# A change to a kernel

A Trainium2 kernel in Tile. Each change is traced through the code before it is run; then its result is given, and at the end why.

## The inputs

From the reference program:

~~~python
D_MODEL = 1024
BATCH = 1
SEQ = 256
DEPTH = 2
GRID_W = 64
CTX_LEN = 256
N_MIXERS = 2
N_A_LAYERS = (DEPTH + N_MIXERS - 1) // N_MIXERS
N_B_LAYERS = DEPTH // N_MIXERS
DN_ALPHA = (2.0 * DEPTH) ** 0.25
DN_BETA = (8.0 * DEPTH) ** -0.25
LN_EPS = 1e-5
CHUNK = 128
ROWS_PER_CHUNK = CHUNK // GRID_W
A_WIDTH = D_MODEL
A_HEADS = 8
A_GROUP = A_WIDTH // A_HEADS
GLA_HEADS = 4
GLA_DK = D_MODEL // 2 // GLA_HEADS
GLA_DV = D_MODEL // GLA_HEADS
GLA_QK = GLA_HEADS * GLA_DK
GLA_V = GLA_HEADS * GLA_DV
GLA_GATE_RANK = 16
GLA_TAU = 16.0
GLA_CHUNK = 64
GLA_IN = 2 * GLA_QK + 2 * GLA_V + 2 * GLA_GATE_RANK
PEER_HEADS = 8
PEER_NKEYS = 128
PEER_EXPERTS = PEER_NKEYS * PEER_NKEYS
PEER_QDIM = 128
PEER_HALF = PEER_QDIM // 2
PEER_TOPK = 16
PEER_BLOCK = 128
CHUNK_2 = 64
PE_DIM = 256
EPS = 1e-6
M_HEADS = 4
M_DK = 256
M_DV = 256
M_QK = M_HEADS * M_DK
M_V = M_HEADS * M_DV
CONV_K = 4
R_HEADS = 4
R_DK = 256
R_DV = 512
R_QK = R_HEADS * R_DK
R_V = R_HEADS * R_DV
def setup_inputs(seed=0):
    out = dict(first_inputs(seed))
    for name, value in second_inputs(seed + 1).items():
        if name != "x":
            out[name + "_2"] = value
    return out
def setup_inputs(seed=0):
    import zlib
    import numpy as np
    out = dict(_drawn_inputs(seed))
    spreads = {}
    factors = {'ctx': 3.191,
     'c_ctx': 4.461,
     'b_mod': 3.118,
     'a_norm_g': 8.0,
     'a_norm_b': 8.0,
     'a_b_s': 22.276,
     'b_w_gate': 2.992,
     'b_gate_bias': 8.0,
     'b_gn_g': 36.356,
     'conv_b_2': 8.0,
     'm_norm_g_2': 3.063,
     'r_norm_g_2': 2.778,
     'b_ff2_2': 3.299,
     'norm3_g_2': 14.737}
    for name, (base, spread) in spreads.items():
        noise = np.random.default_rng([zlib.crc32(name.encode()), seed]).standard_normal(out[name].shape)
        drawn = base * np.exp(spread * noise) if base else spread * noise
        out[name] = __import__('jax').numpy.asarray(drawn.astype(out[name].dtype))
    for name, factor in factors.items():
        out[name] = (out[name] * factor).astype(out[name].dtype)
    return out
~~~

## The kernel

This version passes the check below. Parts that the changes do not touch are left out, as marked.

~~~python
from contextlib import ExitStack
import numpy as np
import concourse.bass as bass
import concourse.tile as tile
import concourse.bacc as bacc
from concourse import mybir
from concourse.bass_utils import run_bass_kernel_spmd
F = mybir.dt.float32
R = mybir.dt.float32r
F16 = mybir.dt.float16
U32 = mybir.dt.uint32
U8 = mybir.dt.uint8
AF = mybir.ActivationFunctionType
OP = mybir.AluOpType
# ... lines 15 to 17 left out
LN_EPS = 1e-5
# ... lines 19 to 34 left out
NIL = Nil()
def drain(gen):
    for _ in gen:
        pass
# ... lines 39 to 42 left out
    for _ in range(n):
# ... lines 44 to 46 left out
def braid(main, n_main, side, n_side):
    done = 0.0
    for _ in main:
        done += n_side / max(n_main, 1)
        while done >= 1.0:
            done -= next(side, None) or 1.0
        yield
    for _ in side:
        yield
class Body:
    def __init__(self, nc, tc, sb, ps, dram, order):
        self.nc, self.tc, self.sb, self.pp, self.dram = nc, tc, sb, ps, dram
        self.order = order
        self.dry = order is None
# ... lines 61 to 64 left out
        self.mm, self.tr = nc.tensor.matmul, nc.tensor.transpose
        self.tick, self.due = 0, []
        self.look = 1
    def t(self, shape, dt=F, tag="", bufs=1):
        if self.dry:
            return NIL
        self.uid += 1
        return self.sb.tile(shape, dt, tag=tag, name=f"{tag}_{self.uid}", bufs=bufs)
    def p(self, shape, tag):
        if self.dry:
            return NIL
        self.uid += 1
        return self.pp.tile(shape, F, tag=tag, name=f"{tag}_{self.uid}", bufs={"acc": 4, "u": 2, "s": 2}[tag])
    def r4(self):
        return self.t([128, 1024], F, "r4", 3)
    def r2(self):
        return self.t([128, 512], F, "k2", 2)
    def r1(self):
        return self.t([128, 256], F, "k1", 6)
    def slot(self, shape, dt=F):
        return self.t(shape, dt, "H", 4)
    def act(self, out, in_, f=AF.Copy, **k):
        self.nc.scalar.activation(out, in_, f, **k)
    def row(self, name, off, n=1024, tile_=None):
        r = self.r4() if tile_ is None else tile_
        if not self.dry:
            a = self.dram[name]
            self.nc.sync.dma_start(r[:, :n], bass.AP(tensor=a.tensor, offset=a.offset + off, ap=[[0, 128], [1, n]]))
        return r
    def later(self, fn, n=1, low=False):
        if not self.dry:
            self.due.append((self.tick + n, low, fn))
# ... lines 97 to 102 left out
    def fill(self, upto):
# ... lines 104 to 106 left out
        while True:
            while self.n_dma < len(o) and self.live < 4:
                nm, j, _ = o[self.n_dma]
# ... lines 110 to 127 left out
    def W(self, name, i, split=True, grow=True):
        if self.dry:
            self.asked.append((name, i, split))
            return (NIL, NIL) if split else NIL
        assert self.order[self.cur] == (name, i, split)
        self.fill(self.look + 1 if grow else 1)
        if split:
            self.ahead -= 1
        else:
            self.live -= 1
        self.tick += 1
        self.settle(False)
        got = self.ready.pop(self.cur)
        self.cur += 1
        return got
    def mm_b(self, ps, w, x, n=128, cols=slice(None)):
        (wh, wl), (xh, xl) = w, x
        for k in range(8):
            a, b = wh[:, k * n:(k + 1) * n], wl[:, k * n:(k + 1) * n]
            self.mm(ps, a, xh[:, k, cols], start=k == 0, stop=False)
            self.mm(ps, a, xl[:, k, cols], start=False, stop=False)
            self.mm(ps, b, xh[:, k, cols], start=False, stop=k == 7)
    def mm_t(self, ps, w, xh, xl, t, start, stop, ds=(0, 1)):
# ... lines 151 to 159 left out
    def mm_a(self, ps, w, xh, xl, start, stop, cols=False):
# ... lines 161 to 163 left out
    def accs(self):
        return [[self.p([128, 512], "acc") for _ in range(2)] for _ in range(2)]
    def gemm_a(self, name, first, x, kd=8, ps=None, cols=False):
        for k in range(kd):
            w = self.W(name, first + k)
            ps = self.accs() if ps is None else ps
            self.mm_a(ps, w, x[0][:, k, :], x[1][:, k, :], k == 0, k == kd - 1, cols and k == kd - 1)
            yield
        self.out = ps
    def run_a(self, *a, **k):
        drain(self.gemm_a(*a, **k))
        return self.out
    def xt(self, src, dst, scale=None, shift=None, nk=8, off=0, tag="s"):
        v = self.nc.vector
        pend = []
        for j in range(nk // 2):
# ... lines 180 to 196 left out
            if scale is not None:
                y = self.t([128, 2, 256], F, "k2", 2)
                sc, sh = scale(2 * j), shift(2 * j)
                v.tensor_scalar(y[:, 0], ps[:, 0], sc, sh, op0=OP.mult, op1=OP.add)
                sc, sh = scale(2 * j + 1), shift(2 * j + 1)
                self.act(y[:, 1], ps[:, 1], AF.Identity, bias=sh, scale=sc)
            self.act(h, y)
            pend = [lambda l=l, y=y, h=h: v.tensor_sub(l, y, h.bitcast(F))]
            yield
        for f in pend:
            f()
    def xt_tiles(self):
        return self.t([128, 8, 256], R, "xth"), self.t([128, 8, 256], R, "xtl")
    def rstd(self, out, var, eps, n=1):
        self.nc.vector.tensor_scalar(out, var, eps, None, op0=OP.add)
        self.nc.gpsimd.tensor_tensor(out, out, self.mhalf if n == 1 else self.mhalf4, op=OP.pow)
    def norm(self, x, n=1024):
        v = self.nc.vector
        nb = max(1, n // 512)
        st, mv = self.t([128, 2, 6], F, "st", 2), self.t([128, 2], F, "mv", 2)
        for j in range(nb):
            v.bn_stats(st[:, j], x[:, j * (n // nb):(j + 1) * (n // nb)])
        v.bn_aggr(mv, st[:, :nb])
        r = self.t([128, 1], F, "rs", 2)
        self.rstd(r, mv[:, 1:2], LN_EPS)
        v.tensor_scalar(x, x, mv[:, 0:1], r, op0=OP.subtract, op1=OP.mult)
    def row_of(self, i, j, s):
        r = self.r4()
        for d in range(2):
            ps = self.p([128, 512], "s")
            for k in range(4):
                src = self.mT[:, i, j, 4 * d + k, s:s + 1]
                self.mm(ps[:, k * 128:(k + 1) * 128], src.to_broadcast([128, 128]), self.ident, start=True, stop=True)
            self.act(r[:, d * 512:(d + 1) * 512], ps)
        return r
# ... lines 232 to 234 left out
        self.col = self.t([128, self.n_col], F, "col")
        self.cT = self.t([128, 8, 32], F, "cT")
        self.nc.vector.memset(self.cT, 0.0)
        self.xl, self.xc = self.t([128, 2, 1024], F, "xl"), self.t([128, 2, 1024], F, "xc")
# ... lines 239 to 243 left out
        self.ident = self.cst[:, 0:128]
        self.upper = self.cst[:, 128:256]
# ... lines 246 to 254 left out
        self.mhalf4 = self.t([128, 4], F, "mhalf")
        self.nc.vector.memset(self.mhalf4, -0.5)
        self.mhalf = self.mhalf4[:, 0:1]
    def c(self, name, a=0, n=None):
        o, w = COLS[name]
        n = w - a if n is None else n
        return self.col[:, o + a:o + a + n]
# ... lines 262 to 265 left out
    def mods(self, i, j, tag="s"):
        v = self.nc.vector
        ps = self.p([128, 256], tag)
        bias = self.k1()
# ... lines 270 to 276 left out
        row = self.k1()
# ... lines 278 to 290 left out
    def fold(self, i, j, ln, s):
        f = self.t([128, 2, 8], F, "fold", 2)
        v = self.nc.vector
        sc, sh = self.mT[:, i, j + 1, :, s], self.mT[:, i, j, :, s]
        g, b = self.c("lngT", ln * 8, 8), self.c("lnbT", ln * 8, 8)
        v.tensor_mul(f[:, 0], g, sc)
        v.tensor_mul(f[:, 1], b, sc)
        v.tensor_add(f[:, 1], f[:, 1], sh)
        return (lambda k: f[:, 0, k:k + 1]), (lambda k: f[:, 1, k:k + 1])
    def affine(self, x, ln, eng):
        g, b = self.row("ln_g", ln * 1024), self.row("ln_b", ln * 1024)
        for t in range(2):
            eng.tensor_tensor(x[:, t], x[:, t], g, op=OP.mult)
            eng.tensor_tensor(x[:, t], x[:, t], b, op=OP.add)
# ... lines 305 to 311 left out
    def mods_half(self, j, half):
        v, tag = self.nc.vector, "u"
        ps = self.p([128, 128], tag)
# ... lines 315 to 322 left out
        row, bias = self.k1()[:, 0:128], self.bmh[:, (2 * j + half) * 128:(2 * j + half + 1) * 128]
# ... lines 324 to 332 left out
    def wide(self, ps, w, kp, x, ts=(0, 1, 2, 3)):
        wh, wl = w
        for k in range(2):
            a, b = wh[:, k * 512:(k + 1) * 512], wl[:, k * 512:(k + 1) * 512]
            xh, xl = x(2 * kp + k)
# ... lines 338 to 343 left out
    def mixer0(self):
        v, nc = self.nc.vector, self.nc
        X = {0: self.xl, 1: self.xc}
        XR, xh, xl, V = self.slot([128, 8, 512]), self.slot([128, 8, 512], R), self.slot([128, 8, 512], R), self.slot([128, 4, 1024])
# ... lines 348 to 367 left out
        drain(braid(chain(self.mods_half(0, 0), self.mods_half(1, 0)), 10, raw(), 8))
        modulate(range(4))
        xin = lambda k: (xh[:, k], xl[:, k])
        accs = lambda: [self.p([128, 512], "acc") for _ in range(4)]
        rest = chain(self.mods_half(0, 1), self.mods_half(1, 1))
        ps = accs()
        for kp in range(4):
            unit = self.wide(ps, self.W("ain", 2 * 4 + kp, grow=kp > 0), kp, xin)
            drain(braid(unit, 8, rest, 7) if kp < 2 else unit)
            if kp == 1:
                modulate(range(4, 8))
        gr, br = self.row("a_g", 0), self.row("a_b", 0)
        sts = self.t([128, 4, 2, 6], F, "mst")
        def gates(g, ps):
            for t in range(4):
                o = V[:, t, (g - 2) * 512:(g - 1) * 512]
                self.act(o, ps[t], AF.Gelu_apprx_tanh)
                v.bn_stats(sts[:, t, g - 2], o)
        gates(2, ps)
        side = chain(*(self.mods(0, j, "u") for j in (2, 3, 4)))
        def group(name, g, x, extra=(), n=0):
            extra = iter(extra)
            ps = accs()
            for kp in range(4):
                unit = self.wide(ps, self.W(name, g * 4 + kp), kp, x)
                m = 3 - kp % 2
                drain(braid(braid(unit, 8, part(side, m), m), 8, part(extra, n), n))
# ... lines 395 to 413 left out
        T4 = [128, 4, 512]
# ... lines 415 to 438 left out
        drain(side)
# ... lines 440 to 442 left out
        ps = accs()
        gs = [None, None]
        fold = None
# ... lines 446 to 457 left out
        for kp in range(4):
            drain(self.wide(ps, self.W("aout", kp), kp, uin))
# ... lines 460 to 463 left out
        drain(sp)
        drain(side)
# ... lines 466 to 474 left out
        fold = self.fold(0, 3, 0, 1)
        ps = accs()
        drain(self.wide(ps, self.W("aout", 4), 0, uin))
        self.look = LOOK
        w = [self.W("aout", 4 + kp, grow=kp == 1) for kp in (1, 2, 3)]
        for kp in (1, 2, 3):
            drain(self.wide(ps, w[kp - 1], kp, uin, (2, 3)))
# ... lines 482 to 485 left out
        for kp in (1, 2, 3):
            drain(self.wide(ps, w[kp - 1], kp, uin, (0, 1)))
            self.fill(min(kp, 2))
        def lat():
            for t in (0, 1):
                mixed(t, 1, ps)
                yield
                normed(t)
                yield
        self.steps(lat(), 4)
        return fold
    def hat_xt(self, x, fold, space=None):
        if space is None:
            xt = self.xt_tiles()
        else:
            sp = self.slot([128, 2, 8, 256], R)
            xt = (sp[:, 0], sp[:, 1])
        self.xt_out = xt
        yield from self.xt(lambda t, k: x[:, t, k * 128:(k + 1) * 128], xt, *fold)
    def routing(self, li, x):
        v, nc, dry = self.nc.vector, self.nc, self.dry
# ... lines 507 to 510 left out
        tv = self.t([128, 2, 8, 16], F, "tv")
        tp = self.t([128, 2, 8, 16], U32, "tp")
        keys = self.t([128, 256], F, "keys")
# ... lines 514 to 555 left out
        sc = score(q)
# ... lines 557 to 572 left out
        vw = lambda a, pat, **k: a if dry else a.rearrange(pat, **k)
# ... lines 574 to 606 left out
        I = []
# ... lines 608 to 639 left out
    def eager(self, ps, name, first, xg, x, hook=None):
# ... lines 641 to 651 left out
    def up(self, li, piece, x, H, xg=None):
# ... lines 653 to 671 left out
    def gate(self, piece, H):
# ... lines 673 to 688 left out
        def mult(t0, ps):
# ... lines 690 to 714 left out
        for i, _ in enumerate(main):
# ... lines 716 to 740 left out
    def peer(self, li, x, sides=None):
        xg = None
        if not isinstance(x, tuple):
            xg = x
# ... lines 745 to 747 left out
        sides = sides or {}
        Hs = [None] * 3
        def with_side(gen, n, key):
            if key in sides:
                gen = braid(gen, n, *sides[key])
            drain(gen)
# ... lines 754 to 757 left out
        acc = self.accs()
        g0, down = self.gate(0, Hs[0]), self.down(li, 0, Hs[0], acc)
        next(g0)
        g1 = self.gate(1, hs(1))
        with_side(self.lead(braid(self.up(li, 1, x, Hs[1]), sizes[1] - EARLY, g0, 33), sizes[1] - 1, down, g1), sizes[1], "u1")
        with_side(braid(down, sizes[0], part(g1, 14), 14), sizes[0], "v0")
        down = self.down(li, 1, Hs[1], acc)
        g2 = self.gate(2, hs(2))
        with_side(self.lead(braid(self.up(li, 2, x, Hs[2]), sizes[2] - EARLY, g1, 19), sizes[2] - 1, down, g2), sizes[2], "u2")
        nxt = self.down(li, 2, Hs[2], acc)
# ... lines 768 to 829 stand in the diff
        r = self.r4()
        return r if self.dry else r.rearrange("p (h t) -> p h t", h=4)
    def ch(self, ap):
        return NIL if self.dry else ap.rearrange("p h (c i) -> p h c i", c=4)
    def sums(self, tot, order):
        e = self.t([128, 4, 4], F, "esum", 2)
        v = self.nc.vector
        v.memset(e[:, :, order[0]:order[0] + 1], 0.0)
        for a, b in zip(order, order[1:]):
            v.tensor_add(e[:, :, b:b + 1], e[:, :, a:a + 1], tot[:, :, a:a + 1])
# ... lines 840 to 869 stand in the diff
                e = self.sums(tot, (3, 2, 1, 0))
                v.tensor_add(e, e, tot)
                v.tensor_tensor(self.ch(X), self.c64(e), self.ch(b), op=OP.subtract)
# ... lines 873 to 989 stand in the diff
            i = lambda c: Qin[:, c * 64:(c + 1) * 64]
            J = (slice(0, 128), slice(128, 256))
            if d == 0:
                todo = [(0, Kin[:, J[0]], 0), (64, T1, 1), (128, T2, 2), (192, T3, 3), (256, Kin[:, J[1]], 2), (320, T4, 3)]
            else:
                todo = [(0, T3, 0), (64, T2, 1), (128, T1, 2), (192, Kin[:, J[1]], 3), (256, T4, 0), (320, Kin[:, J[0]], 1)]
            for o, k, c in todo:
# ... lines 997 to 1032 stand in the diff
        v, n = self.nc.vector, len(ps)
        st, mv = self.t([128, 4, 6], F, "hst", 2), self.t([128, 4, 2], F, "hmv", 2)
        for h in range(n):
            v.bn_stats(st[:, h], ps[h])
        for h in range(n):
            v.bn_aggr(mv[:, h], st[:, h:h + 1])
        r, nb = self.t([128, 4], F, "hr", 2), self.t([128, 4], F, "hnb", 2)
        var = mv[:, :, 1]
        yield
        if scale is not None:
            v.tensor_mul(nb, var, scale)
            v.tensor_mul(nb, nb, scale)
            var = nb
        self.rstd(r, var, eps, 4)
        yield
        if scale is not None:
            v.tensor_mul(r, r, scale)
        v.scalar_tensor_tensor(nb, mv[:, :, 0], -1.0, r, op0=OP.mult, op1=OP.mult)
        for h in range(n):
            o = out[h] if isinstance(out, list) else out[:, h * 256:(h + 1) * 256]
            if h % 2:
                self.act(o, ps[h], AF.Identity, bias=nb[:, h:h + 1], scale=r[:, h:h + 1])
            else:
                v.tensor_scalar(o, ps[h], mv[:, h, 0:1], r[:, h:h + 1], op0=OP.subtract, op1=OP.mult)
    def rms_of(self, x):
# ... lines 1058 to 1064 left out
    def rms(self, x):
        ss, ys = self.rms_of(x), [self.r4() for _ in range(2)]
# ... lines 1067 to 1079 left out
    def fresh_a(self, name, first, xg, xt, done=0):
        g = self.gemm_a(name, first, xt)
        for _ in range(1 - done):
            next(xg)
        for _ in range(3):
            next(xg)
            next(g)
            next(g)
# ... lines 1088 to 1095 stand in the diff
        def go():
            if next(gen, self) is not self:
                self.later(go, gap, True)
        self.later(go, n, True)
    def m_gates(self, L, xt):
        nc, v = self.nc, self.nc.vector
        gw = self.k1()[:, 0:64]
        nc.sync.dma_start(gw, self.dram["gif"][L])
        gs = self.t([128, 8, 16], R, "k1", 6)
        gf = self.vw(gw, "p (k n) -> p k n", k=8)
# ... lines 1106 to 1125 left out
        self.act(ga, ga, AF.Exp, scale=-1.0)
        self.act(ga, ga, AF.Ln, bias=1.0)
# ... lines 1128 to 1142 left out
        ps = [self.p([128, 384], "acc") for _ in range(4)]
# ... lines 1144 to 1162 left out
        ps = [self.p([128, val(0, 0).shape[-1]], g) for g in "uuss"]
# ... lines 1164 to 1191 left out
    def block2(self, L, x):
        nc, v = self.nc, self.nc.vector
        vw = self.vw
        xt = self.xt_tiles()
        self.col2 = self.t([128, self.n_col2], F, "col2")
        nc.sync.dma_start(self.col2, self.dram[f"col{L}"])
        xg = self.turned(self.rms(x), "n1", L, xt)
# ... lines 1199 to 1201 left out
        A, self.sT = vw(As[:, 0:4096], "p (n t) -> p n t", n=16), vw(As[:, 4096:5632], "p (h t) -> p h t", h=4)
        mv, mo = vw(B[:, 0:2056], "p (t h e) -> p t h e", t=2, h=4), vw(B[:, 2056:4104], "p (t e) -> p t e", t=2)
        br = self.row("b_in", L * N_IN + 2048)
        gates = self.m_gates(L, xt)
# ... lines 1206 to 1208 left out
        ps = self.fresh_a(f"kmv{L}", 0, xg, xt)
# ... lines 1210 to 1234 left out
        br = self.row("b_in", L * N_IN + 3072)
        ps = self.run_a(f"kmo{L}", 0, xt)
# ... lines 1237 to 1293 left out
        br = self.row("b_in", L * N_IN + GM_OFF)
        ps = self.run_a(f"kgm{L}", 0, xt)
        G = self.slot([128, 2, 2, 1024])
        self.gated(ps, G[:, 0], br, AF.Sigmoid)
        ps = self.run_a(f"kbm{L}", 0, ym)
# ... lines 1299 to 1304 left out
        br = self.row("b_in", L * N_IN + GM_OFF + 1024)
        ps = self.run_a(f"kgr{L}", 0, xt)
# ... lines 1307 to 1309 left out
        ps = self.run_a(f"kbr{L}", 0, (yh, yl), kd=16, cols=True)
# ... lines 1311 to 1316 left out
        xg = self.xt(lambda t, k: G[:, 1, t, k * 128:(k + 1) * 128], xm)
        next(pe)
        next(xg)
        drain(pe)
        ps = self.fresh_a(f"kout{L}", 0, xg, xm, 1)
        self.add_to(x, ps)
        xt = self.xt_tiles()
        xg = self.turned([x[:, t] for t in range(2)], "n2", L, xt)
        acc, fq, ss = self.accs(), [], []
# ... lines 1326 to 1329 left out
        br = self.row("b_ff2", L * 1024)
# ... lines 1331 to 1350 left out
        xt = self.xt_tiles()
        xg = self.turned([x[:, t] for t in range(2)], "n3", L, xt)
        self.later(lambda: ss.__setitem__(slice(0, 2), self.rms_of(x)), 2)
        ps = self.fresh_a(f"kpg{L}", 0, xg, xt)
# ... lines 1355 to 1398 left out
N_IN = 12296
RV_OFF = 4096 + 8 + 2048
GM_OFF = RV_OFF + 4096
# ... lines 1402 to 1407 left out
        cols[n] = (o, a.shape[1])
# ... lines 1409 to 1411 left out
def _tcol(a):
    return a.reshape(-1, 128).T
# ... lines 1414 to 1425 left out
def body(b, out):
# ... lines 1427 to 1429 left out
    fold = b.mixer0()
    if STAGE == "xhat":
        b.settle()
        return dump(b.xl)
    def first():
        yield from b.hat_xt(b.xc, fold)
        b.affine(b.xc, 0, nc.gpsimd)
    def mods1(*js):
        for i, j in js:
            yield from b.mods(i, j, "u")
    def late1():
# ... lines 1441 to 1448 stand in the diff
                b.act(b.xl[:, t, d * 512:(d + 1) * 512], acc[t][d])
# ... lines 1450 to 1475 stand in the diff
    b.rot = b.t([128, 2048], F, "xc")
    nc.sync.dma_start(b.rot, b.dram["rot"])
    for L in range(2):
        b.block2(L, b.xl)
    fg, ss = b.row("final_g", 0), b.rms_of(b.xl)
    for t in range(2):
        y = b.r4()
        v.scalar_tensor_tensor(y, b.xl[:, t], ss[t], fg, op0=OP.mult, op1=OP.mult)
        nc.sync.dma_start(out[:, t], y)
def kernel(**I):
    I = {k: np.asarray(v) for k, v in I.items()}
# ... lines 1487 to 1489 left out
    a["cT"] = np.ascontiguousarray(np.stack([_tcol(I["c"][0]), _tcol(I["c_ctx"])], axis=-1))
    bm = np.zeros((12, 4, 32, 256), f32)
    bm[:, :, 0] = bm[:, :, 1] = I["b_mod"].reshape(12, 4, 256)
    a["b_mod"] = bm.reshape(12, 128, 256)
    bm = np.zeros((4, 32, 4, 128), f32)
    bm[:, 0] = bm[:, 1] = I["b_mod"][0, 0:2048].reshape(4, 4, 128).transpose(1, 0, 2)
    a["b_modh"] = bm.reshape(128, 512)
    a["modh"] = np.ascontiguousarray(I["w_mod"][0][:, 0:2048].reshape(4, 2, 128, 4, 512).transpose(3, 0, 2, 1, 4)).reshape(16, 128, 1024)
    col = [("lngT", np.concatenate([_tcol(I["ln_g"][i, j]) for i in range(2) for j in range(2)], axis=1)),
           ("lnbT", np.concatenate([_tcol(I["ln_b"][i, j]) for i in range(2) for j in range(2)], axis=1)),
# ... lines 1500 to 1505 stand in the diff
    a["col"] = _cols(col, COLS)
    for L in range(2):
        bif = np.zeros((128, 2), f32)
        for j in range(2):
            bif[0:4, j] = b2[L, 4096 + 4 * j:4100 + 4 * j]
        a[f"col{L}"] = _cols([
            ("n2", _tcol(I["norm2_g_2"][L])), ("n3", _tcol(I["norm3_g_2"][L])),
            ("bcm", _tcol(b2[L, 0:2048])), ("bcr", _tcol(b2[L, 4104:6152])), ("cb", _tcol(I["conv_b_2"][L])),
            ("cw", np.concatenate([_tcol(I["conv_w_2"][L, j]) for j in range(4)], axis=1)),
# ... lines 1515 to 1531 left out
    a["wsT"] = np.ascontiguousarray(I["a_w_s"][0].transpose(2, 0, 1))
    a["ln_g"], a["ln_b"] = I["ln_g"].reshape(-1), I["ln_b"].reshape(-1)
    a["a_g"], a["a_b"] = I["a_norm_g"].reshape(-1), I["a_norm_b"].reshape(-1)
    w = I["b_w_in"][0]
    a["bq"], a["bk"], a["bv"], a["br"] = _cunits(w[:, 0:512]), _cunits(w[:, 512:1024]), _kunits(w[:, 1024:2048]), _kunits(w[:, 2048:3072])
    a["bgl"] = np.ascontiguousarray(w[:, 3072:3104].reshape(8, 128, 32).transpose(1, 0, 2)).reshape(128, 256)
    wg = np.zeros((2, 32, 512), f32)
    for d in range(2):
# ... lines 1540 to 1546 stand in the diff
    pos = np.arange(256, dtype=f32)
    inv = (f32(10000.0) ** (-np.arange(0, 256, 2, dtype=f32) / f32(256))).astype(f32)
    ang = inv[:, None] * pos[None, :]
    lg = np.log(1.0 - np.exp2(-5.0 - np.arange(4)))
    df = np.arange(256)[None, :] - r[:, None]
    gam = [np.where(df >= 0, np.exp(np.maximum(df, 0) * lg[h]) / 16.0, 0.0) for h in range(4)]
    a["rot"] = np.ascontiguousarray(np.concatenate(gam + [np.cos(ang), np.sin(ang), ns.reshape(128, 512)], axis=1).astype(f32))
# ... lines 1554 to 1571 left out
    dry = Body(NIL, NIL, NIL, NIL, NIL, None)
    dry.n_cst, dry.n_col, dry.n_col2 = n_cst, n_col, n_col2
    body(dry, NIL)
    nc = bacc.Bacc("TRN2", target_bir_lowering=False, num_devices=1)
    dram = {n: nc.dram_tensor(f"in_{n}", v.shape, F, kind="ExternalInput").ap() for n, v in a.items()}
# ... lines 1577 to 1579 left out
        ps = st.enter_context(tc.tile_pool(name="ps", bufs=1, space=bass.MemoryType.PSUM))
# ... lines 1581 to 1588 left out
~~~

## The check

Each version is built for the chip and then run in the instruction-level simulator with its race detector on. The run must end, and the outputs must be finite and agree with the reference within bounds. A version can fail by a data race, a semaphore race, a deadlock, NaN or inf, wrong values, a read of memory that it has not written, or a refusal by the build. The simulator fills memory that was never written with NaN and refuses most reads of bytes that still belong to an earlier tile. Tile gives a tile its slot at its first write; tiles of one tag take their slots in the order in which the code first writes them, while other ready work may be reordered; a deadlock over slots is found when the kernel is built. The race detector takes semaphore waits and drains, with what follows from them, as order. Queue order serves between TensorE's matmuls and transposes, except in the row-tile case below; on another engine it does not order a compute instruction's write after an earlier compute instruction's read, whatever the distance. It also counts as data races, when nothing orders them, two engines on one PSUM bank and 32-partition quadrant, reads included; two matmuls from different row tiles of one tiling mode into one bank and quadrant; and two Pool instructions in which different Q7 cores both read or both write the same 16 partitions, the cores being counted from each operand's start partition. A wait on an engine's compute instruction covers its earlier compute instructions. Most reads of SBUF or PSUM bytes last written under another tensor's name are refused, padding included.

## Change 1, to the kernel above

~~~diff
--- before.py
+++ after.py
@@ -768,62 +768,70 @@
         with_side(self.lead(braid(down, sizes[1] - EARLY, g2, 33), sizes[1] - 1, nxt), sizes[1], "v1")
         with_side(nxt, sizes[2], "v2")
         return acc
-    def post(self, x, acc, g, j, s):
-        g = self.row_of(*g)
-        yield
-        v = self.nc.vector
+    def post_row(self, *g):
+        self.post_g = self.row_of(*g)
+        yield
+    def post(self, x, acc):
+        v, g = self.nc.vector, self.post_g
         for t in range(2):
             tm = self.r4()
             for d in range(2):
                 v.tensor_mul(tm[:, d * 512:(d + 1) * 512], acc[t][d], g[:, d * 512:(d + 1) * 512])
+            yield
             v.scalar_tensor_tensor(x[:, t], x[:, t], ALPHA, tm, op0=OP.mult, op1=OP.add)
             yield
             self.norm(x[:, t])
             yield
     def bc(self, ap, shape):
         return NIL if self.dry else ap.to_broadcast(shape)
-    def gla_gates(self, x, wsp):
+    def gla_low(self, x):
         nc, v = self.nc, self.nc.vector
         gw = self.k1()
-        nc.sync.dma_start(gw, self.dram["bgl"])
+        nc.sync.dma_start(gw, self.dram["bgl"] if not self.dry else NIL)
+        yield
         gh, gl = self.t([128, 256], R, "k1", 6), self.t([128, 256], R, "k1", 6)
         self.act(gh, gw)
         v.tensor_sub(gl, gw, gh.bitcast(F))
+        yield
         ps = self.p([32, 256], "s")
         self.mm_b(ps, (gh, gl), x, n=32)
-        gT = self.k1()[:32, :]
-        self.act(gT, ps)
-        yield
-        for d in range(2):
-            wg = wsp if d == 0 else self.r2()
-            wg = wg[0:32]
-            nc.sync.dma_start(wg, self.dram["wg"][d])
-            A, M = self.r4v(), self.r4v()
-            for hp in range(2):
-                ps = self.p([128, 2, 256], "s")
-                for k in range(2):
-                    h = 2 * hp + k
-                    self.mm(ps[:, k], wg[:, h * 128:(h + 1) * 128], gT, start=True, stop=True)
-                    bias = self.c("gbT", d * 4 + h, 1)
-                    self.act(A[:, h], ps[:, k], AF.Abs, bias=bias)
-                    v.tensor_scalar(M[:, h], ps[:, k], bias, 0.0, op0=OP.add, op1=OP.min)
-            self.act(A, A, AF.Exp, scale=-1.0)
-            self.act(A, A, AF.Ln, bias=1.0)
-            v.tensor_sub(M, M, A)
-            yield
-            b = A
-            reset = self.k1()
-            v.memset(reset, 1.0)
-            if not self.dry:
-                v.memset(reset[:, 0::64], 0.0)
-            for h in range(4):
-                v.tensor_tensor_scan(b[:, h], reset, M[:, h], 0.0, op0=OP.mult, op1=OP.add)
-            tot = self.t([128, 4, 4], F, "tot", 2)
-            if not self.dry:
-                v.tensor_copy(tot, b[:, :, 63::64])
-            yield
-            self.gate_out = (b, M, tot)
-            yield d
+        self.gT = self.t([32, 256], F, "keys")
+        yield
+        self.act(self.gT, ps)
+    def gla_gate(self, d, wsp):
+        nc, v = self.nc, self.nc.vector
+        wg = wsp[0:32]
+        nc.sync.dma_start(wg, self.dram["wg"][d] if not self.dry else NIL)
+        A, M = self.r4v(), self.r4v()
+        yield
+        for hp in range(2):
+            ps = self.p([128, 2, 256], "s")
+            for k in range(2):
+                h = 2 * hp + k
+                self.mm(ps[:, k], wg[:, h * 128:(h + 1) * 128], self.gT, start=True, stop=True)
+            yield
+            for k in range(2):
+                h = 2 * hp + k
+                bias = self.c("gbT", d * 4 + h, 1)
+                self.act(A[:, h], ps[:, k], AF.Abs, bias=bias)
+                v.tensor_scalar(M[:, h], ps[:, k], bias, 0.0, op0=OP.add, op1=OP.min)
+        self.act(A, A, AF.Exp, scale=-1.0)
+        self.act(A, A, AF.Ln, bias=1.0)
+        yield
+        v.tensor_sub(M, M, A)
+        b = A
+        reset = self.k1()
+        nc.gpsimd.memset(reset, 1.0)
+        nc.gpsimd.memset(reset[:, 0::64], 0.0)
+        yield
+        for h in range(4):
+            v.tensor_tensor_scan(b[:, h], reset, M[:, h], 0.0, op0=OP.mult, op1=OP.add)
+            if h == 1:
+                yield
+        tot = self.t([128, 4, 4], F, "tot", 2)
+        v.tensor_copy(tot, b[:, :, 63::64])
+        self.gate_out = (b, M, tot)
+        yield
     def k1(self):
         return self.t([128, 256], F, "k1", 6)
     def r4v(self):
@@ -840,30 +848,19 @@
         return e
     def c64(self, ap):
         return self.bc(ap[:, :, :, None], [128, 4, 4, 64])
-    def gla_ctx(self, x):
-        nc, v = self.nc, self.nc.vector
-        A = self.slot([128, 5632])
-        kT = A[:, 0:1024] if self.dry else A[:, 0:1024].rearrange("p (h t) -> p h t", h=4)
-        vv = A[:, 1024:3072] if self.dry else A[:, 1024:3072].rearrange("p (t e) -> p t e", t=2)
-        kfT = A[:, 3072:4096] if self.dry else A[:, 3072:4096].rearrange("p (t h d) -> p t h d", t=2, h=4)
-        self.S = self.t([128, 2, 4, 256], F, "xc")
-        gates = self.gla_gates(x, A[:, 5120:5632])
-        next(gates)
+    def gla_keys(self, x):
+        v, vw = self.nc.vector, self.vw
+        A = self.A = self.slot([128, 5632])
+        kT = vw(A[:, 0:1024], "p (h t) -> p h t", h=4)
+        self.kf = [vw(A[:, o:o + 1024], "p (t h d) -> p t h d", t=2, h=4) for o in (3072, 4096)]
+        yield from self.gla_low(x)
         for h in range(4):
             ps = self.p([128, 256], "u")
             self.mm_b(ps, self.W("bk", h), x)
+            yield
             self.act(kT[:, h], ps)
-            yield
-        ps = self.accs()
-        gemm = self.gemm_a("bv", 0, x, ps=ps)
-        for _ in range(3):
-            next(gemm)
-            yield
-        for d in gates:
-            if d is None:
-                next(gemm, None)
-                yield
-                continue
+        for d in range(2):
+            yield from self.gla_gate(d, A[:, 5120:5632])
             b, g, tot = self.gate_out
             X = self.r4v()
             if d == 0:
@@ -873,117 +870,103 @@
             else:
                 e = self.sums(tot, (0, 1, 2, 3))
                 v.tensor_tensor(self.ch(X), self.c64(e), self.ch(b), op=OP.add)
+                yield
                 v.tensor_sub(X, X, g)
+            yield
             self.act(X, X, AF.Exp, scale=1.0 / 16)
+            yield
             v.tensor_mul(X, X, kT)
-            next(gemm, None)
-            yield
-            if d == 0:
-                drain(gemm)
-                for t in range(2):
-                    for c in range(2):
-                        self.act(vv[:, t, c * 512:(c + 1) * 512], ps[t][c])
+            yield
+            yield
             for hp in range(2):
-                q = self.p([128, 2, 2, 128], "u")
+                q = self.p([128, 2, 2, 128], "s")
                 for k in range(2):
                     for t in range(2):
                         self.tr(q[:, t, k, :], X[:, 2 * hp + k, t * 128:(t + 1) * 128], self.ident)
-                self.act(kfT[:, :, 2 * hp:2 * hp + 2, :], q)
-            yield
+                self.act(self.kf[d][:, :, 2 * hp:2 * hp + 2, :], q)
+            yield
+    def gla_state(self, ps):
+        vv = self.vw(self.A[:, 1024:3072], "p (t e) -> p t e", t=2)
+        for t in range(2):
+            for c in range(2):
+                self.act(vv[:, t, c * 512:(c + 1) * 512], ps[t][c])
+        self.S = self.t([128, 2, 4, 256], F, "xc")
+        yield
+        for d in range(2):
             for hp in range(2):
-                q = self.p([128, 2, 256], "u")
+                q = self.p([128, 2, 256], "s")
                 for k in range(2):
                     h = 2 * hp + k
                     for t in range(2):
-                        self.mm(q[:, k], kfT[:, t, h, :], vv[:, t, h * 256:(h + 1) * 256], start=t == 0, stop=t == 1)
+                        self.mm(q[:, k], self.kf[d][:, t, h, :], vv[:, t, h * 256:(h + 1) * 256], start=t == 0, stop=t == 1)
                 self.act(self.S[:, d, 2 * hp:2 * hp + 2, :], q)
-            yield
+                yield
     def gla_lat(self, x):
-        nc, v = self.nc, self.nc.vector
+        nc, v, vw = self.nc, self.nc.vector, self.vw
         C = self.slot([128, 5632])
-        view = lambda o, n, pat, **k: C[:, o:o + n] if self.dry else C[:, o:o + n].rearrange(pat, **k)
-        kT = view(0, 1024, "p (h t) -> p h t", h=4)
-        vv = view(1024, 2048, "p (t e) -> p t e", t=2)
-        rr = view(3072, 2048, "p (t e) -> p t e", t=2)
-        qT = view(3072, 1024, "p (h t) -> p h t", h=4)
-        gates = self.gla_gates(x, C[:, 5120:5632])
-        next(gates)
-        for h in range(4):
-            ps = self.p([128, 256], "u")
-            self.mm_b(ps, self.W("bq", h), x)
-            self.act(qT[:, h], ps, scale=128 ** -0.5)
-        for h in range(4):
-            ps = self.p([128, 256], "u")
-            self.mm_b(ps, self.W("bk", h), x)
-            self.act(kT[:, h], ps)
-        ps = self.accs()
-        gv = self.gemm_a("bv", 0, x, ps=ps)
+        kT = vw(C[:, 0:1024], "p (h t) -> p h t", h=4)
+        vv = vw(C[:, 1024:3072], "p (t e) -> p t e", t=2)
+        rr = vw(C[:, 3072:5120], "p (t e) -> p t e", t=2)
+        qT = vw(C[:, 3072:4096], "p (h t) -> p h t", h=4)
         K = []
-        for d in gates:
-            next(gv, None)
-            next(gv, None)
-            if d is None:
-                continue
-            b, g, tot = self.gate_out
-            T = self.slot([128, 5, 1024])
-            e = self.sums(tot, (0, 1, 2, 3) if d == 0 else (3, 2, 1, 0))
-            if d == 1:
+        def gates():
+            yield from self.gla_low(x)
+            for d in range(2):
+                yield from self.gla_gate(d, C[:, 5120:5632])
+                b, g, tot = self.gate_out
+                T = self.slot([128, 5, 1024])
+                e = self.sums(tot, (0, 1, 2, 3) if d == 0 else (3, 2, 1, 0))
+                if d == 1:
+                    v.tensor_tensor(self.ch(b), self.c64(tot), self.ch(b), op=OP.subtract)
+                    yield
+                    v.tensor_add(b, b, g)
+                hv = lambda i: T if self.dry else T[:, i, :].rearrange("p (h t) -> p h t", h=4)
+                tv = lambda i: T if self.dry else T[:, 3 + i // 2, (i % 2) * 512:(i % 2) * 512 + 512].rearrange("p (h j) -> p h j", h=4)
+                Qin, Qs, Kin = hv(0), hv(1), hv(2)
+                T1, T2, T3, T4 = (tv(i) for i in range(4))
+                E = self.r4v()
+                self.act(E, b, AF.Exp, scale=1.0 / 16)
+                self.act(e, e, AF.Exp, scale=1.0 / 16)
+                yield
+                v.tensor_mul(Qin, qT, E)
+                E = self.r4v()
+                self.act(E, b, AF.Exp, scale=-1.0 / 16)
+                yield
                 v.tensor_tensor(self.ch(b), self.c64(tot), self.ch(b), op=OP.subtract)
-                v.tensor_add(b, b, g)
-            hv = lambda i: T if self.dry else T[:, i, :].rearrange("p (h t) -> p h t", h=4)
-            tv = lambda i: T if self.dry else T[:, 3 + i // 2, (i % 2) * 512:(i % 2) * 512 + 512].rearrange("p (h j) -> p h j", h=4)
-            Qin, Qs, Kin = hv(0), hv(1), hv(2)
-            T1, T2, T3, T4 = (tv(i) for i in range(4))
-            E = self.r4v()
-            self.act(E, b, AF.Exp, scale=1.0 / 16)
-            v.tensor_mul(Qin, qT, E)
-            self.act(e, e, AF.Exp, scale=1.0 / 16)
-            v.tensor_tensor(self.ch(Qs), self.ch(Qin), self.c64(e), op=OP.mult)
-            E = self.r4v()
-            self.act(E, b, AF.Exp, scale=-1.0 / 16)
-            v.tensor_mul(Kin, kT, E)
-            v.tensor_tensor(self.ch(b), self.c64(tot), self.ch(b), op=OP.subtract)
-            E = self.r4v()
-            self.act(E, b, AF.Exp, scale=1.0 / 16)
-            v.tensor_mul(E, E, kT)
-            dec = self.t([128, 4, 4], F, "dec", 2)
-            self.act(dec, tot, AF.Exp, scale=1.0 / 16)
-            lo, hi = slice(0, 64), slice(64, 128)
-            blk = lambda a, c: a[:, :, c * 64:(c + 1) * 64]
-            db = lambda c, n: self.bc(dec[:, :, c:c + 1], [128, 4, n])
-            if d == 0:
-                self.act(T1[:, :, lo], blk(E, 0))
-                self.act(T1[:, :, hi], blk(Kin, 1))
-                self.act(T4[:, :, lo], blk(E, 2))
-                self.act(T4[:, :, hi], blk(Kin, 3))
-                self.act(T2[:, :, hi], blk(E, 1))
-                v.tensor_tensor(T2[:, :, lo], blk(E, 0), db(1, 64), op=OP.mult)
-                v.tensor_tensor(T3, T2, db(2, 128), op=OP.mult)
-            else:
-                self.act(T1[:, :, lo], blk(Kin, 2))
-                self.act(T1[:, :, hi], blk(E, 3))
-                self.act(T4[:, :, lo], blk(Kin, 0))
-                self.act(T4[:, :, hi], blk(E, 1))
-                self.act(T2[:, :, lo], blk(E, 2))
-                v.tensor_tensor(T2[:, :, hi], blk(E, 3), db(2, 64), op=OP.mult)
-                v.tensor_tensor(T3, T2, db(1, 128), op=OP.mult)
-            K.append((Qin, Qs, Kin, T1, T2, T3, T4))
-        drain(gv)
-        for t in range(2):
-            for c in range(2):
-                self.act(vv[:, t, c * 512:(c + 1) * 512], ps[t][c])
-        ps = self.run_a("br", 0, x)
-        gn = self.row("gn_g", 0)
-        for t in range(2):
-            for c in range(2):
-                o = rr[:, t, c * 512:(c + 1) * 512]
-                self.act(o, ps[t][c], AF.Silu)
-            nc.gpsimd.tensor_tensor(rr[:, t], rr[:, t], gn, op=OP.mult)
-        cm = self.t([128, 2, 2, 128], U8, "k1", 6)
-        for s in range(2):
-            v.tensor_scalar(cm[:, 0, s], self.upper, -1.0, None, op0=OP.is_ge)
-            v.tensor_scalar(cm[:, 1, s], self.upper, -1.0, None, op0=OP.is_lt)
-            v.tensor_tensor(cm[:, 1, s], cm[:, 1, s], self.ident, op=OP.add)
+                E2 = self.r4v()
+                self.act(E2, b, AF.Exp, scale=1.0 / 16)
+                dec = self.t([128, 4, 4], F, "dec", 2)
+                self.act(dec, tot, AF.Exp, scale=1.0 / 16)
+                yield
+                v.tensor_tensor(self.ch(Qs), self.ch(Qin), self.c64(e), op=OP.mult)
+                yield
+                v.tensor_mul(Kin, kT, E)
+                yield
+                E = E2
+                v.tensor_mul(E, E, kT)
+                yield
+                lo, hi = slice(0, 64), slice(64, 128)
+                blk = lambda a, c: a[:, :, c * 64:(c + 1) * 64]
+                db = lambda c, n: self.bc(dec[:, :, c:c + 1], [128, 4, n])
+                if d == 0:
+                    self.act(T1[:, :, lo], blk(E, 0))
+                    self.act(T1[:, :, hi], blk(Kin, 1))
+                    self.act(T4[:, :, lo], blk(E, 2))
+                    self.act(T4[:, :, hi], blk(Kin, 3))
+                    self.act(T2[:, :, hi], blk(E, 1))
+                    v.tensor_tensor(T2[:, :, lo], blk(E, 0), db(1, 64), op=OP.mult)
+                    yield
+                    v.tensor_tensor(T3, T2, db(2, 128), op=OP.mult)
+                else:
+                    self.act(T1[:, :, lo], blk(Kin, 2))
+                    self.act(T1[:, :, hi], blk(E, 3))
+                    self.act(T4[:, :, lo], blk(Kin, 0))
+                    self.act(T4[:, :, hi], blk(E, 1))
+                    self.act(T2[:, :, lo], blk(E, 2))
+                    v.tensor_tensor(T2[:, :, hi], blk(E, 3), db(2, 64), op=OP.mult)
+                    yield
+                    v.tensor_tensor(T3, T2, db(1, 128), op=OP.mult)
+                K.append((Qin, Qs, Kin, T1, T2, T3, T4))
         def att(h, d):
             Qin, Qs, Kin, T1, T2, T3, T4 = (k[:, h] for k in K[d])
             p = self.p([128, 384], "s")
@@ -997,36 +980,73 @@
                 self.mm(p[:, o:o + 64], k, i(c), start=True, stop=True)
             a = self.t([128, 3, 128], F, "k2", 2)
             nc.gpsimd.memset(a, 0.0)
-            if not self.dry:
-                p3 = p.rearrange("p (a b) -> p a b", a=3)
-                s = slice(0, 3, 2) if d == 0 else slice(1, 3)
-                o = 1 if d == 0 else 0
+            p3 = vw(p, "p (a b) -> p a b", a=3)
+            s = slice(0, 3, 2) if d == 0 else slice(1, 3)
+            o = 1 if d == 0 else 0
+            def keep():
                 v.copy_predicated(a[:, s], cm[:, d], p3[:, s])
                 self.act(a[:, o], p3[:, o])
-            return a
-        ps = self.accs()
-        for h in range(4):
-            a0, a1 = att(h, 0), att(h, 1)
-            Q0, Q1 = K[0][1], K[1][1]
+            return a, keep
+        ys = []
+        def heads():
+            yield from gates()
+            ys.extend(self.r4() for _ in range(2))
+            for h in range(4):
+                (a0, keep0), (a1, keep1) = att(h, 0), att(h, 1)
+                yield
+                keep0()
+                keep1()
+                yield
+                Q0, Q1 = K[0][1], K[1][1]
+                o = self.p([128, 2, 256], "u")
+                for t in range(2):
+                    r = slice(t * 128, (t + 1) * 128)
+                    vh = [vv[:, j, h * 256:(h + 1) * 256] for j in range(2)]
+                    self.mm(o[:, t], Q0[:, h, r], self.S[:, 0, h, :], start=True, stop=False)
+                    self.mm(o[:, t], Q1[:, h, r], self.S[:, 1, h, :], start=False, stop=False)
+                    if t == 0:
+                        todo = [(a0[:, 0], 0), (a1[:, 0], 1), (a1[:, 2], 0)]
+                    else:
+                        todo = [(a0[:, 1], 0), (a0[:, 2], 1), (a1[:, 1], 1)]
+                    for n, (l, j) in enumerate(todo):
+                        self.mm(o[:, t], l, vh[j], start=False, stop=n == 2)
+                yield
+                e = slice(h * 256, (h + 1) * 256)
+                yield from self.head_steps([o[:, t] for t in range(2)], [y[:, e] for y in ys], LN_EPS)
+        cm = self.t([128, 2, 2, 128], U8, "k1", 6)
+        for s in range(2):
+            v.tensor_scalar(cm[:, 0, s], self.upper, -1.0, None, op0=OP.is_ge)
+            v.tensor_scalar(cm[:, 1, s], self.upper, -1.0, None, op0=OP.is_lt)
+            v.tensor_tensor(cm[:, 1, s], cm[:, 1, s], self.ident, op=OP.add)
+        side = heads()
+        def tick(n=1):
+            if not self.dry:
+                for _ in range(n):
+                    next(side, None)
+        for nm, dst, sc in (("bq", qT, 128 ** -0.5), ("bk", kT, 1.0)):
+            for h in range(4):
+                ps = self.p([128, 256], "u")
+                self.mm_b(ps, self.W(nm, h), x)
+                self.later(lambda d=dst[:, h], p=ps, sc=sc: self.act(d, p, scale=sc))
+                tick()
+        for _ in self.gemm_a("bv", 0, x):
+            tick()
+        for t in range(2):
+            for c in range(2):
+                self.act(vv[:, t, c * 512:(c + 1) * 512], self.out[t][c])
+        for _ in self.gemm_a("br", 0, x, cols=True):
+            tick(2)
+        if not self.dry:
+            drain(side)
+        ps = self.out
+        for c in range(2):
             for t in range(2):
-                o = ps[t][h // 2][:, (h % 2) * 256:(h % 2 + 1) * 256]
-                r = slice(t * 128, (t + 1) * 128)
-                vh = [vv[:, j, h * 256:(h + 1) * 256] for j in range(2)]
-                self.mm(o, Q0[:, h, r], self.S[:, 0, h, :], start=True, stop=False)
-                self.mm(o, Q1[:, h, r], self.S[:, 1, h, :], start=False, stop=False)
-                if t == 0:
-                    todo = [(a0[:, 0], 0), (a1[:, 0], 1), (a1[:, 2], 0)]
-                else:
-                    todo = [(a0[:, 1], 0), (a0[:, 2], 1), (a1[:, 1], 1)]
-                for n, (l, j) in enumerate(todo):
-                    self.mm(o, l, vh[j], start=False, stop=n == 2)
-        for t in range(2):
-            y = self.r4()
-            self.head_norm([ps[t][h // 2][:, (h % 2) * 256:(h % 2 + 1) * 256] for h in range(4)], y, LN_EPS)
-            v.tensor_mul(rr[:, t], rr[:, t], y)
+                o = rr[:, t, c * 512:(c + 1) * 512]
+                self.act(o, ps[t][c], AF.Silu)
+                v.tensor_mul(o, o, ys[t][:, c * 512:(c + 1) * 512] if ys else NIL)
         xt = self.xt_tiles()
-        drain(self.xt(lambda t, k: rr[:, t, k * 128:(k + 1) * 128], xt))
-        return self.run_a("bout", 0, xt)
+        xg = self.xt(lambda t, k: rr[:, t, k * 128:(k + 1) * 128], xt, lambda k: self.c("gn", k, 1))
+        return self.fresh_a("bout", 0, xg, xt)
     def head_norm(self, ps, out, eps, scale=None):
         drain(self.head_steps(ps, out, eps, scale))
     def head_steps(self, ps, out, eps, scale=None):
@@ -1088,8 +1108,8 @@
         drain(xg)
         drain(g)
         return self.out
-    def vw(self, a, pat, **k):
-        return a if self.dry else a.rearrange(pat, **k)
+    def vw(self, ap, pat, **k):
+        return ap if self.dry else ap.rearrange(pat, **k)
     def steps(self, gen, n, gap=1):
         if self.dry:
             return
@@ -1441,8 +1461,9 @@
         yield from b.hat_xt(b.xl, b.fold(0, 3, 0, 0))
         b.affine(b.xl, 0, nc.gpsimd)
         yield
-    acc = b.peer(0, first(), {"v0": (mods1((0, 5), (1, 0), (1, 1)), 30),
-                               "v2": (braid(mods1((1, 2)), 10, late1(), 10), 10)})
+        yield from b.post_row(0, 5, 1)
+    acc = b.peer(0, first(), {"v0": (mods1((0, 5), (1, 0), (1, 1)), 34),
+                              "v2": (braid(mods1((1, 2)), 11, late1(), 11), 11)})
     if STAGE == "cffn":
         for t in range(2):
             for d in range(2):
@@ -1450,26 +1471,37 @@
         return dump(b.xl)
     def late2():
         yield from b.hat_xt(b.xc, b.fold(1, 0, 1, 1), True)
-    sides = {"u0": (b.post(b.xc, acc, (0, 5, 1), None, 1), 30), "v0": (mods1((1, 3), (1, 4), (1, 5)), 30),
-             "v2": (late2(), 8)}
+        yield from b.gla_keys(b.xt_out)
+        yield from b.post_row(0, 5, 0)
+    sides = {"u0": (b.post(b.xc, acc), 30), "v0": (mods1((1, 3), (1, 4), (1, 5)), 34),
+             "v2": (late2(), 42)}
     acc = b.peer(0, b.xt_out, sides)
-    xc = b.xt_out
-    ctx = b.gla_ctx(xc)
-    post = b.post(b.xl, acc, (0, 5, 0), None, 0)
-    drain(post)
+    xc, low = b.xt_out, []
+    post = b.post(b.xl, acc)
     if STAGE == "xbhat":
+        drain(post)
         return dump(b.xl)
-    drain(ctx)
-    drain(b.hat_xt(b.xl, b.fold(1, 0, 1, 0)))
-    b.affine(b.xl, 1, nc.gpsimd)
+    def lat():
+        yield from post
+        yield from b.hat_xt(b.xl, b.fold(1, 0, 1, 0))
+        b.affine(b.xl, 1, nc.gpsimd)
+    side = lat()
+    for _ in range(4):
+        next(side)
+    for _ in b.gemm_a("bv", 0, xc):
+        next(side, None)
+    drain(side)
+    b.steps(b.gla_state(b.out), 1)
     ps = b.gla_lat(b.xt_out)
-    drain(b.post(b.xl, ps, (1, 2, 0), None, 0))
+    drain(b.post_row(1, 2, 0))
+    drain(b.post(b.xl, ps))
     if STAGE == "xa1hat":
         return dump(b.xl)
-    drain(b.hat_xt(b.xl, b.fold(1, 3, 2, 0)))
-    b.affine(b.xl, 2, nc.gpsimd)
-    acc = b.peer(1, b.xt_out)
-    drain(b.post(b.xl, acc, (1, 5, 0), None, 0))
+    def again():
+        yield from b.hat_xt(b.xl, b.fold(1, 3, 2, 0))
+        b.affine(b.xl, 2, nc.gpsimd)
+    acc = b.peer(1, again(), {"v2": (b.post_row(1, 5, 0), 1)})
+    drain(b.post(b.xl, acc))
     b.affine(b.xl, 3, v)
     if STAGE == "xb1":
         return dump(b.xl)
@@ -1500,6 +1532,7 @@
            ("bsT", I["a_b_s"][0].T),
            ("gbT", _tcol(I["b_gate_bias"][0].reshape(-1)))]
     b2 = I["b_in_2"]
+    col.append(("gn", _tcol(I["b_gn_g"].reshape(-1))))
     col.append(("n1", np.concatenate([_tcol(I["norm1_g_2"][L]) for L in range(2)], axis=1)))
     r = np.arange(128)
     col.append(("sel", ((r[:, None] % 8 == np.arange(8)[None, :]) & (r[:, None] < 16)).astype(f32)))
@@ -1540,7 +1573,6 @@
         wg[d, 16 * d:16 * d + 16] = I["b_w_gate"][0, d]
     a["wg"] = wg
     a["bout"] = _kunits(I["b_w_out"][0])
-    a["gn_g"] = I["b_gn_g"].reshape(-1)
     ns = np.zeros((128, 4, 128), f32)
     for h in range(4):
         ns[h, h] = -1.0
~~~

### Trace

1. The hunks in order.
- Hunk 1: `post` splits into `post_row` (an r4 tile kept in `self.post_g`) and `post`. `gla_gates` splits into `gla_low` (k1 tiles, PSUM "s", `gT` moved to tag "keys") and `gla_gate` (r4, k1, "tot"; the `reset` memsets move to Pool).
- Hunk 2: `gla_ctx` becomes `gla_keys`; slot `A`, two `kf` views at 3072 and 4096.
- Hunk 3: transposes go to "s"; new `gla_state` writes `vv` and `self.S` ("xc"); `gla_lat` turns the gates into a generator; the third E, an r4 tile, becomes E2.
- Hunk 4: `keep` is deferred; `heads` takes `ys` (two r4) and "u"; the `cm` block (k1) moves ahead of the gates; `head_steps` gets lists of 2; `self.xt` gets a scale and no shift; `fresh_a("bout")`.
- Hunks 5 to 9: `vw` renames an argument; `body` is reordered; column "gn" is added and `gn_g` removed.

2. Does `A` overlap itself? kT 0:1024, vv 1024:3072, kf[0] 3072:4096, kf[1] 4096:5120, wg 5120:5632. The ranges are disjoint and end at 5632, the slot width.

3. Does the dry pass record the same weights? `tick` and `drain(side)` are skipped when dry, and `gates`/`heads` contain no `self.W`. `gla_keys` calls `W("bk", h)` inside a side that runs in both passes with the same yields. `steps` returns in dry, and `gla_state` asks for no weights. The order matches.

4. Do the r4 slots (bufs 3) suffice for `post_g`? In late2 `post_row` follows `gla_keys`, whose tiles A, M, X have their readers written earlier. In `post`: g and one of tm0, tm1 are live at once, and g is last read in the t=1 multiply. After the first `peer`, `routing` and `up` may also take r4 tiles while g waits; those lines are left out.

5. r4 in `gates()`, d=0. A(b) takes slot 0, M slot 1 (last read by the scan), E slot 2, the second E slot 1. E2 needs slot 2, freed after `tensor_mul(Qin, qT, E)`, which is written earlier. For d=1, M is last read at `tensor_add(b, b, g)`, before the first E. `ys` take slots freed by b and E. No cycle here.

6. When does each step of `heads` get traced? Ticks: 8 in bq/bk, 8 in bv, 16 in br. `gla_low` has 3 yields. `gla_gate` has 1+2+1+1+1+1 = 7. The d=0 tail has 7 yields (ticks 11 to 17), and `tensor_mul(Qin, qT, E)` falls in tick 12. The `later` copies of qT and kT are due one `W` later: kT[3] settles at the first bv `W`, before tick 9. Kin is written near tick 15. Those reads follow their writes. d=1 spans ticks 18 to 32 (7 + 8), so the heads run in `drain(side)`, after the `vv` copies, and the Silu into `rr` (which overlaps qT) comes after every qT read.

7. Is `self.S` written before the heads read it? `steps(gla_state, 1)` advances one step per tick as a low-priority item: 1 + 4 steps plus the last. The settle rule is left out. There are 24 `W` calls before the heads, against 6 steps. The PSUM `ps` of the context bv is read in step one, before the lat bv needs its four "acc" slots.

8. Does the tag "k1" (bufs 6) hold with `cm` now first? `cm` is written at the start of `gla_lat` and last read in `keep` for h=3. Later k1 tiles: gw, gh, gl, reset(d=0), reset(d=1). With `cm` that is six, exactly `bufs=6`; `gT` moved to "keys". `xt` uses "k2". No seventh printed k1 tile comes before `keep`, so the count fits.

9. The "k2" tag (bufs 2) and "s" (bufs 2) in heads: a0, a1 and p0, p1 per head. The next head's pair waits for readers written earlier. `keep0` closes over its own `a`, `p3`, `s`, `o`, as each `att` call has its own frame. The group in `o[:, 1]` starts with `start=True` after the `o[:, 0]` group ends; the Trainium skill, PSUM — Partial Sum Buffer, states that this clears bits and not data, so `o[:, 0]` survives.

10. The two Pool memsets on `reset` write the same partitions from start partition 0, so the same cores write them. Tile orders the writes and the VectorE scan. SBUF operands are legal on Pool.

11. Does `head_steps` cope with n=2? `heads` calls `self.head_steps([o[:, t] for t in range(2)], ...)`, so `n = len(ps) = 2`. The tile is `mv = self.t([128, 4, 2], F, "hmv", 2)`, and `for h in range(n): v.bn_aggr(mv[:, h], ...)` writes only h = 0, 1. Then `var = mv[:, :, 1]` spans all four h, and with `scale` None, `self.rstd(r, var, eps, 4)` runs `tensor_scalar(out, var, eps, ...)` over columns 0 to 3. Columns h = 2, 3 of this `mv` tile have no writer. Before the change this path always passed four heads. These lines of `head_steps` are printed outside the diff and are unchanged. The first call, h=0 in `drain(side)`, reads `mv[:, 2:4, 1]` from bytes either never written (NaN fill) or left by an earlier tile. The GLA head norm precedes `block2`, so no printed line writes "hmv" earlier. `scalar_tensor_tensor(nb, mv[:, :, 0], ...)` repeats the read. By the third call the slot holds bytes of call one's tile only in h = 0, 1, which get rewritten; h = 2, 3 stay unwritten. Only columns 0, 1 of `r` and `nb` feed the output, so the NaN would not reach `ys`, yet the read of unwritten memory happens on every schedule.

12. Does `xt` accept a missing shift? The call is `self.xt(..., xt, lambda k: self.c("gn", k, 1))`, so `shift=None`. The printed branch runs `sc, sh = scale(2 * j), shift(2 * j)` when `scale is not None`, which would call None. Lines 180 to 196 are left out and may hold a scale-only branch ahead of it; `turned` uses norm columns with no evident shift. The printed lines do not settle it. If no such branch exists, tracing stops in the dry pass.

13. `again()` passed to `peer` takes the same generator path as `first()`; `cols=True` handling in `mm_a` is left out. The "gn" column, 8 wide, multiplies per feature on partitions after the transpose, equal to the removed row multiply.

14. Weighing. The missing shift would come first, at build, but rests on unprinted lines. The r4 pressure of step 4 is only possible. The fault the printed lines show on every schedule is `var = mv[:, :, 1]` read over four heads when two were written. The forecast is a read of memory never written, with NaN on the way as the nearest alternative report.

Verdict before the run: it reads memory that it has not written, or goes out of bounds (chance of passing: 22 in 100).

### Result

The version read memory that it had not written, or went out of bounds.

~~~text
RuntimeError: Attempt to read data for sbuf tensor hmv_3978_23532 (id: 3473) accessed memory that's partially uninitialized
~~~

## Trying a fix

Step 11 found this fault. The refused tensor hmv_3978_23532 (id: 3473) is its `mv` tile, and "partially uninitialized" fits columns 2 and 3, unwritten for two inputs. A repair must size `mv`, `r`, `nb` and the `pow` exponent by `n`; `mv[:, :, 0]` is mended too.

~~~diff
--- before.py
+++ after.py
@@ -210,5 +210,5 @@
     def rstd(self, out, var, eps, n=1):
         self.nc.vector.tensor_scalar(out, var, eps, None, op0=OP.add)
-        self.nc.gpsimd.tensor_tensor(out, out, self.mhalf if n == 1 else self.mhalf4, op=OP.pow)
+        self.nc.gpsimd.tensor_tensor(out, out, self.mhalf4[:, 0:n], op=OP.pow)
     def norm(self, x, n=1024):
         v = self.nc.vector
@@ -1052,10 +1052,10 @@
     def head_steps(self, ps, out, eps, scale=None):
         v, n = self.nc.vector, len(ps)
-        st, mv = self.t([128, 4, 6], F, "hst", 2), self.t([128, 4, 2], F, "hmv", 2)
+        st, mv = self.t([128, n, 6], F, "hst", 2), self.t([128, n, 2], F, "hmv", 2)
         for h in range(n):
             v.bn_stats(st[:, h], ps[h])
         for h in range(n):
             v.bn_aggr(mv[:, h], st[:, h:h + 1])
-        r, nb = self.t([128, 4], F, "hr", 2), self.t([128, 4], F, "hnb", 2)
+        r, nb = self.t([128, n], F, "hr", 2), self.t([128, n], F, "hnb", 2)
         var = mv[:, :, 1]
         yield
@@ -1064,5 +1064,5 @@
             v.tensor_mul(nb, nb, scale)
             var = nb
-        self.rstd(r, var, eps, 4)
+        self.rstd(r, var, eps, n)
         yield
         if scale is not None:
~~~

Every column of `mv` now has a `bn_aggr`, so both reads of it cover written data, and all operands of the `pow` have n columns. Calls with four inputs keep their shapes, and no tag needs a larger slot. The run reached the simulator, so the missing shift of step 12 did not stop the build. What remains is a fault later in the attention output, the "gn" scaling or the `peer` that takes `again()`, which the stop may have hidden. A pass is more likely than not. Chance of passing: 80 in 100.

The patched version passed the check.

The pass confirms that the unwritten columns of `mv` were the fault and that no second one hid behind it (the patched version was not run on a chip). The patch cures it: each column read is now written first, with no order added and nothing given up. The forecast's "both reads of it" leaves out a third, `mv[:, h, 0:1]`, which touches written columns only. Its "must size" is too strong: by the code, keeping four-wide tiles and slicing the full-width operands to `n` columns would remove the same read. No hunk was tested alone.

## Why change 1 failed

The rule comes from the check and the message: most reads of bytes of a tile that nothing has written are refused, and so was this one of `mv`. The lines of `head_steps` also stand in the kernel before the change, where `gla_lat` passed a list over `range(4)`, so every h was written.

By the code, only the checker objects: the operations are elementwise, and the final `for h in range(n)` reads columns 0 and 1 only, so the stale columns reach no output (not run on a chip).

The trace in hindsight. Step 11 decided it, by the right cause. The counts of steps 6 to 8 hold on recount: 32 ticks, 24 `W` calls, six k1 tiles.

Steps 4, 7, 12 and 13 rested on left-out lines. The doubt of step 12, the missing shift in `self.xt`, is settled: the kernel was built and ran, and the patched version keeps that call. The r4 pressure of step 4 is settled too, since the build found no deadlock over slots and the patched version keeps those lines. The pass bears out steps 7 and 13 as well.

To carry over. When a change calls an unchanged helper with a shorter list than before, compare each fixed-size tile in the helper with the `range(n)` loops that write it, and check every full-width slice or literal width that reads it afterwards.
